# A change to a kernel

A Trainium2 kernel in raw Bass. Each change is traced through the code before it is run; then its result is given, and at the end why.

## The inputs

From the reference program:

~~~python
D_MODEL = 2048
BATCH = 1
SEQ = 256
DEPTH = 2
CHUNK = 64
N_MIXERS = 2
N_FOX = (DEPTH + 1) // 2
N_RWKV = DEPTH // 2
FOX_HEADS = 16
FOX_HEAD_DIM = D_MODEL // FOX_HEADS
Q_BLOCK = 128
RWKV_HEAD_DIM = 64
RWKV_HEADS = D_MODEL // RWKV_HEAD_DIM
DECAY_LORA = 96
AAA_LORA = 96
GATE_LORA = 256
D_FF = 5632
CONV_WIDTH = 3
NORM_EPS = 1e-6
GN_EPS = 64e-5
kernel_name = "hybrid_fox_rwkv7_convffn_adaln"
_drawn_inputs = setup_inputs
def setup_inputs(seed: int = 0) -> dict:
    key = jax.random.key(seed)
    ks = jax.random.split(key, 32)
    D, F, H, N = D_MODEL, D_FF, FOX_HEADS, RWKV_HEAD_DIM
    nrm = lambda k, shape, s: jax.random.normal(k, shape, jnp.float32) * s
    return {
        "x": nrm(ks[0], (BATCH, SEQ, D), 1.0),
        "c": nrm(ks[1], (BATCH, D), 1.0),
        "mod_w": nrm(ks[2], (DEPTH, D, 6 * D), 0.5 * D ** -0.5),
        "mod_b": nrm(ks[3], (DEPTH, 6 * D), 0.01),
        "norm_g": 1.0 + nrm(ks[4], (DEPTH, 4, D), 0.05),
        "fox_w_in": nrm(ks[5], (N_FOX, D, 3 * D + H), D ** -0.5),
        "fox_b_f": jax.random.uniform(ks[6], (N_FOX, H), jnp.float32, 1.0, 5.0),
        "fox_w_out": nrm(ks[7], (N_FOX, D, D), D ** -0.5),
        "rwkv_mu": jax.random.uniform(ks[8], (N_RWKV, 6, D), jnp.float32),
        "rwkv_w0": jax.random.uniform(ks[9], (N_RWKV, D), jnp.float32, -6.0, -1.0),
        "rwkv_w1": nrm(ks[10], (N_RWKV, D, DECAY_LORA), D ** -0.5),
        "rwkv_w2": nrm(ks[11], (N_RWKV, DECAY_LORA, D), 0.1 * DECAY_LORA ** -0.5),
        "rwkv_a0": nrm(ks[12], (N_RWKV, D), 0.1),
        "rwkv_a1": nrm(ks[13], (N_RWKV, D, AAA_LORA), D ** -0.5),
        "rwkv_a2": nrm(ks[14], (N_RWKV, AAA_LORA, D), 0.1 * AAA_LORA ** -0.5),
        "rwkv_g1": nrm(ks[15], (N_RWKV, D, GATE_LORA), D ** -0.5),
        "rwkv_g2": nrm(ks[16], (N_RWKV, GATE_LORA, D), GATE_LORA ** -0.5),
        "rwkv_k_k": 0.85 + nrm(ks[17], (N_RWKV, D), 0.05),
        "rwkv_k_a": 1.0 + nrm(ks[18], (N_RWKV, D), 0.05),
        "rwkv_r_k": nrm(ks[19], (N_RWKV, RWKV_HEADS, N), 0.1),
        "rwkv_w_r": nrm(ks[20], (N_RWKV, D, D), D ** -0.5),
        "rwkv_w_k": nrm(ks[21], (N_RWKV, D, D), D ** -0.5),
        "rwkv_w_v": nrm(ks[22], (N_RWKV, D, D), D ** -0.5),
        "rwkv_w_o": nrm(ks[23], (N_RWKV, D, D), D ** -0.5),
        "rwkv_gn_w": 1.0 + nrm(ks[24], (N_RWKV, D), 0.05),
        "rwkv_gn_b": nrm(ks[25], (N_RWKV, D), 0.01),
        "ffn_w_in": nrm(ks[26], (DEPTH, D, 2 * F), D ** -0.5),
        "ffn_conv_w": nrm(ks[27], (DEPTH, CONV_WIDTH, 2 * F), CONV_WIDTH ** -0.5),
        "ffn_conv_b": nrm(ks[28], (DEPTH, 2 * F), 0.01),
        "ffn_w_out": nrm(ks[29], (DEPTH, F, D), F ** -0.5),
    }
def setup_inputs(seed=0):
    import zlib
    import numpy as np
    out = dict(_drawn_inputs(seed))
    spreads = {}
    factors = {'rwkv_w1': 8.0,
     'rwkv_w2': 8.0,
     'rwkv_a0': 4.289,
     'rwkv_a1': 4.235,
     'rwkv_a2': 4.248,
     'rwkv_gn_w': 4.083,
     'rwkv_gn_b': 8.0,
     'ffn_conv_b': 8.0}
    for name, (base, spread) in spreads.items():
        noise = np.random.default_rng([zlib.crc32(name.encode()), seed]).standard_normal(out[name].shape)
        drawn = base * np.exp(spread * noise) if base else spread * noise
        out[name] = __import__('jax').numpy.asarray(drawn.astype(out[name].dtype))
    for name, factor in factors.items():
        out[name] = (out[name] * factor).astype(out[name].dtype)
    return out
~~~

## The kernel

This version passes the check below. Parts that the changes do not touch are left out, as marked.

~~~python
import math
from contextlib import ExitStack
import numpy as np
import concourse.bass as bass
from concourse import mybir
F32 = mybir.dt.float32
F32R = mybir.dt.float32r
I32 = mybir.dt.int32
ALU = mybir.AluOpType
ACT = mybir.ActivationFunctionType
AX_X = mybir.AxisListType.X
ds = bass.ds
P = 128
D = 2048
S = 256
FF = 5632
KT = D // P
FT = FF // P
TT = S // P
SLAB = 256
NSLAB = D // SLAB
HEADS = 16
LORA = 96
HD = 64
CH = S // HD
# ... lines 26 to 35 left out
C_CONVW = 544
C_CONVB = C_CONVW + 6 * 2 * FT
C_ALL = C_CONVB + 2 * 2 * FT
MODT = 96
# ... lines 40 to 116 left out
class Steps:
# ... lines 118 to 120 left out
    def inc(self, name):
        n = self.next - len(self.first)
        due = self.first[self.next] if n < 0 else self.names[n % len(self.names)]
        assert due == name, (due, name)
        self.next += 1
        return self.sem, 1
    def at(self, name, i=0):
        if name in self.first:
            return self.sem, self.first.index(name) + 1
        return self.sem, i * len(self.names) + (len(self.first) + self.names.index(name) + 1)
    def ended(self, i):
        assert self.first
        return self.sem, i * len(self.names) + len(self.first)
def at_start(i, n):
    return isinstance(i, int) and i == 0 and n <= 0
# ... lines 136 to 142 left out
def trunk(nc, a, out):
# ... lines 144 to 154 left out
    ph_chunk = Phase(8, "m" * KT, gemv=2)
# ... lines 156 to 161 left out
    with ctx:
# ... lines 163 to 167 left out
        O_XS = O_X + 4 * KT * S
        O_RAW = O_XS + 8 * KT * S
        O_HI = O_RAW + NR * 4096
        O_LO = O_HI + NH * 4096
        O_ACT = O_LO + NH * 4096
        O_SMALL = O_ACT + 8 * FT * S
        def at(name, offset, shape, dt=F32):
            n = 4
            for s in shape[1:]:
                n *= s
            return nc.alloc_sbuf_tensor_at(name, shape, dt, offset=offset), offset + n
# ... lines 179 to 204 left out
        rs = take(small, "rs", [P, S])
# ... lines 206 to 243 left out
        rk, _ = at("rk", O_ACT, [P, KT, 2, S])
        O_V = O_ACT + 8 * KT * S
        O_HB = O_V + 8 * KT * S
        vfm, _ = at("vfm", O_V, [P, KT, S])
# ... lines 248 to 252 left out
        ta = take(r, "ta", [LORA, S])
# ... lines 254 to 257 left out
        r1 = [O_XS, O_RAW]
        r2 = [O_HI, O_ACT]
        r3 = [O_V + 4 * KT * S, o_hb_end]
        U = [P, 2, S]
        sig = take(r1, "sig", [P, 2, 2, S])
        dec = take(r1, "dec", U)
        kkr = take(r1, "kkr", U)
        sqk = take(r1, "sqk", U)
        tmpa = take(r1, "tmpa", U)
        kp = take(r1, "kp", U)
        pinv = take(r1, "pinv", U)
        bneg = take(r1, "bneg", U)
        zsb = take(r1, "zsb", [P, 2, CH, HD])
        lnm = take(r1, "lnm", [P, 2, CH, HD])
        pcum = take(r1, "pcum", [P, 2, CH, HD + 1])
        csum = take(r1, "csum", [P, 2 * CH * HD])
        keep = take(r1, "keep", [P, 2 * CH * HD])
        khat, vloc = pinv, tmpa
# ... lines 276 to 278 left out
        gate = [take(r2, f"gate{q}", U) for q in range(2)]
        bonv = [take(r2, f"bonv{q}", U) for q in range(2)]
# ... lines 281 to 284 left out
        lw = take(r3, "lw", [P, 4, SLAB])
        yc = take(r3, "yc", U)
        sqy = take(r3, "sqy", U)
        ysb = take(r3, "ysb", U)
        pend = [take(small, f"pend{q}", [P, 2, CH]) for q in range(2)]
# ... lines 290 to 292 left out
        nr8 = take(r1, "nr8", [P, 8])
        sd8 = take(r1, "sd8", [P, 8])
        nrb = take(small, "nrb", [P, 8, HD])
        sdb = take(r3, "sdb", [P, 8, HD])
# ... lines 297 to 301 left out
        ps = [duo[b // 2][:, b % 2, :] for b in range(4)]
# ... lines 303 to 306 left out
        eps = [con[:, K_EPS:K_EPS + 1], con[:, K_EPS + 1:K_EPS + 2]]
# ... lines 308 to 318 left out
        def steps(name, names, first=""):
            return Steps(sem(name), names, first)
# ... lines 321 to 339 left out
        at_a = steps("at_a", "e00 e01 e10 e11 hi0 hi1")
        up = [dict(a1=steps(f"up{n}_a1", "t0 t1 g"), a2=steps(f"up{n}_a2", "t0 t1 hi"),
                   s1=steps(f"up{n}_s1", "side"), s2=steps(f"up{n}_s2", "side"),
                   u1=steps(f"up{n}_u1", "u"), u2=steps(f"up{n}_u2", "u"),
                   v1=steps(f"up{n}_v1", "p0 p1 c0 c1"), v2=steps(f"up{n}_v2", "p0 p1 c0 c1 prod lo"),
                   z=steps(f"up{n}_z", "zero")) for n in range(2)]
        lo_a = steps("lo_a", "tw ta tg")
        mix_zero = steps("mix_zero", "zero")
# ... lines 348 to 357 stand in the diff
        pr_v = steps("pr_v", "ub0 arb0 lk0 ub1 arb1 lk1 ln tb "
                     + " ".join(f"u{n}p{p}" for n in range(1, LEVELS) for p in range(2)), "hka nka hw0 one keep cz cst pone")
        sc_pe = steps("sc_pe", " ".join(f"rhs{c} sa{c} m{c} y{c}" for c in range(CH - 1)) + f" rhs{CH - 1} sa{CH - 1} "
                      f"y{CH - 1} mean var vx")
        sc_a = steps("sc_a", " ".join(f"rhs{c} sa{c}" for c in range(CH)) + " y sqy sd hi")
        sc_v = steps("sc_v", "st0a st0b " + " ".join(f"sp{c}a sp{c}b st{c}a st{c}b" for c in range(1, CH - 1))
                     + " yc rd rs yn gn0 gn1 bo o lo", "first")
        fin_pe = steps("fin_pe", " ".join(f"x{n}" for n in range(8)))
# ... lines 366 to 377 left out
        def flat(t):
            return t[:, :, :].rearrange("p a s -> p (a s)")
# ... lines 380 to 402 left out
        def waited(engine):
            engine.nop(nofuse=True)
# ... lines 405 to 416 left out
        def _(sp):
# ... lines 418 to 480 left out
            sp.wait_ge(*norm[2]["a"].at("hi7"))
            sp.dma_start(lvl[:, :, :], a["consts"][:, K_LEVEL:K_LEVEL + LEVELS * P].rearrange(
                "p (l s) -> p l s", l=LEVELS)).then_inc(lvl_in, 16)
            def lora_second(i):
                sp.dma_start(lw[0:LORA, 0, :], a["rwkv_w2"][0][:, ds(i * SLAB, SLAB)]).then_inc(lw_in, 16)
                sp.dma_start(lw[0:LORA, 1, :], a["rwkv_a2"][0][:, ds(i * SLAB, SLAB)]).then_inc(lw_in, 16)
                sp.dma_start(lw[:, 2:4, :], a["rwkv_g2"][0].rearrange("(k p) n -> p k n", p=P)[
                    :, :, ds(i * SLAB, SLAB)]).then_inc(lw_in, 16)
            def gemv_pieces(i, ks):
                for k in ks:
                    slot = ph_chunk.raw(k)
                    if not at_start(i, k - NR + 1):
                        sp.wait_ge(gemv_used, i * (KT // 2) + ((k - NR) // 2 + 1))
                    u, kt = divmod(2 * k, KT)
                    sp.dma_start(slots[slot].rearrange("p (k n) -> p k n", k=2),
                                 mod_w[1][:, kt:kt + 2, ds(i * 1024 + (32 * P + u * 512), 512)]).then_inc(raw_in[slot], 16)
# ... lines 497 to 507 stand in the diff
            sp.wait_ge(gemv_used, ph_chunk.iters * KT // 2)
            out_pieces(ph_rwkv_out, w_o, 4)
            up_pieces(1)
            out_pieces(ph_down[1], w_down[1], DOWN_PIECES)
            for n in range(8):
                sp.wait_ge(*fin_a.at(f"x{n}"))
                cols = slice((n // 2) * 4 * P, (n // 2 + 1) * 4 * P)
                sp.dma_start(out[0].rearrange("(t p) d -> p t d", p=P)[:, n % 2, cols],
                             xout[:, n % 2, cols]).then_inc(out_done, 16)
            sp.wait_ge(out_done, 16 * 8)
        @block.gpsimd
        def _(pool):
            def sum_squares(n):
                o = outp[n]
                for s in range(NSLAB - 1):
                    pool.wait_ge(*o["a"].at("sq", s))
                    src = sq[:, 2 * s:2 * s + 2, :].rearrange("p t s -> p (t s)")
                    if s == 0:
                        pool.tensor_copy(sqsum[:, :], src).then_inc(*o["g"].inc("add"))
                    else:
                        pool.wait_ge(*o["g"].at("add", s - 1))
                        pool.tensor_tensor(sqsum[:, :], sqsum[:, :], src, ALU.add).then_inc(*o["g"].inc("add"))
            sum_squares(0)
            sum_squares(1)
            def products(i, q):
                t0, g_ = i * 2, hd_g
                if at_start(i, 0):
# ... lines 535 to 542 stand in the diff
                pool.tensor_copy(pcol[:, 3, :], col[:, ds(t0 + C_RK, 2)]).then_inc(*g_.inc("c3"))
                pool.tensor_copy(kkr[:, :, :], rk[:, ds(t0, 2), 1, :]).then_inc(*g_.inc("k"))
                pool.wait_ge(*g_.at("k", i))
                waited(pool)
                for p in range(2):
                    pool.tensor_scalar(kkr[:, p, :], kkr[:, p, :], pcol[:, 0, p:p + 1], None,
                                       ALU.mult).then_inc(*g_.inc(f"kk{p}"))
                pool.wait_ge(*g_.at("kk1", i))
                pool.tensor_tensor(sqk[:, :, :], kkr[:, :, :], kkr[:, :, :], ALU.mult).then_inc(*g_.inc("sqk"))
                for p in range(2):
                    pool.wait_ge(*hd_a.at(f"sa{p}", i))
                    waited(pool)
                    pool.tensor_scalar(tmpa[:, p, :], sig[:, 1, p, :], pcol[:, 1, p:p + 1], pcol[:, 2, p:p + 1],
                                       ALU.mult, ALU.add).then_inc(*g_.inc(f"t{p}"))
                pool.wait_ge(*g_.at("t1", i))
# ... lines 558 to 572 stand in the diff
            products(1, 1)
            with pool.Fori(1, ph_chunk.iters // 2) as i2:
                products(i2 * 2, 0)
                products(i2 * 2 + 1, 1)
# ... lines 577 to 579 left out
        def _(sc):
# ... lines 581 to 615 left out
            def out_proj(n, ph, per_slab, following=None):
                o = outp[n]
                def result(i, s):
                    slab = i * 4 + s
                    sc.wait_ge(w_used, ph.weight(i, (s + 1) * per_slab - 1))
                    src = ps[s][:, :].rearrange("p (m t) -> p m t", m=2)
# ... lines 622 to 671 left out
            def fox_q(i):
                sc.wait_ge(w_used, ph_fox.weight(i, 3))
                sc.activation(qf[:, :, :], ps[0][:, :].rearrange("p (m t) -> p m t", m=2), ACT.Copy,
                              scale=float(P) ** -0.5).then_inc(*fx_a.inc("q"))
# ... lines 676 to 722 left out
            def up_proj(n):
# ... lines 724 to 728 left out
                def taps(i, half, steps_):
                    sc.wait_ge(*s["u2" if half else "u1"].at("u", i))
                    for m in range(2):
                        c = i * 2 + (half * FT + m)
                        sc.activation(vb[:, 2 * half + m, :], ub[:, 2 * half + m, 2:S + 2], ACT.Identity,
                                      bias=col[:, ds(c + (C_CONVB + 2 * FT * n), 1)],
                                      scale=col[:, ds(c + (C_CONVW + 2 * FT * (3 * n + 2)), 1)]).then_inc(
# ... lines 736 to 832 left out
            def sigmoids(i):
                t0 = i * 2
                sc.wait_ge(*hd_pe.at("lora", i))
                for b, nm in enumerate(("sw", "sa")):
# ... lines 837 to 856 stand in the diff
                    if turn:
                        sc.wait_ge(*sc_pe.at(name, n_))
                        sc.activation((rhs_s if name[0] == "r" else sa)[:, :, :].rearrange("p a s -> p (a s)"),
                                      bank[:, 0:2 * HD], ACT.Copy).then_inc(*sc_a.inc(name))
                def tokens_out(name, dst, b):
                    if prep:
# ... lines 863 to 865 left out
                def z_out(n):
                    if prep:
                        for p in range(2):
                            sc.wait_ge(*pr_pe.at(f"z{n}p{p}", i))
                            sc.activation(zsb[:, p, :, :].rearrange("p c s -> p (c s)"), ps[p][:, 0:S],
                                          ACT.Copy).then_inc(*pr_a.inc(f"z{n}p{p}"))
                def gemv_result(u):
                    if prep:
                        sc.wait_ge(gemv_used, i * (KT // 2) + 4 * (u + 1))
                        sc.activation(mfin[:, 0:512], ps[7][:, :], ACT.Copy).then_inc(gemv_out, 1)
# ... lines 876 to 878 left out
                out("sa0", ps[5])
                tokens_out("k", ktok, 3)
                for c in range(1, CH):
                    out(f"rhs{c}", ps[4])
                    out(f"sa{c}", ps[5])
# ... lines 884 to 909 stand in the diff
            x_hi(3)
            up_proj(1)
            out_proj(3, ph_down[1], DOWN_PIECES)
            for n in range(8):
# ... lines 914 to 917 left out
        def _(v):
# ... lines 919 to 943 left out
            def adaln_out(ph, i, u=0):
                n = unit_cols[ph] // P
                t = i * (n * ph.units) + (unit_tile0[ph] + u * n)
                v.wait_ge(mod_summed, ph.unit(i, u))
                v.tensor_tensor(mod[:, ds(t, n)], pmod[:, 0:n], col[:, ds(t + C_MODB, n)], ALU.add).then_inc(mod_written, 1)
# ... lines 949 to 973 left out
            def x_norm(n):
                s = norm[n]
                layer, which = divmod(n, 2)
                scale = MODT * layer + 3 * KT * which + KT
# ... lines 978 to 1221 left out
            for j in range(3):
# ... lines 1223 to 1227 left out
                def rkv_body(i, first):
                    def both(what):
# ... lines 1230 to 1243 left out
            v.tensor_tensor(ncol[:, :], ncol[:, :], hka[:, :], ALU.add).then_inc(*pr_v.inc("nka"))
            v.tensor_scalar(hw0[:, :, :], col[:, C_W0:C_W0 + 2 * KT].rearrange("p (b t) -> p b t", b=2), 0.5, None,
                            ALU.mult).then_inc(*pr_v.inc("hw0"))
            v.memset(keep[:, :], 1.0).then_inc(*pr_v.inc("one"))
            v.wait_ge(*pr_v.at("one"))
            v.memset(keep[:, :].rearrange("p (c s) -> p c s", s=HD)[:, :, 0:1], 0.0).then_inc(*pr_v.inc("keep"))
            v.memset(cst[:, :, :], 0.0).then_inc(*pr_v.inc("cz"))
            v.wait_ge(*pr_v.at("cz"))
            v.tensor_copy(cst[:, :, 0], cact[:, :]).then_inc(*pr_v.inc("cst"))
            v.memset(pcum[:, :, :, 0:1], 1.0).then_inc(*pr_v.inc("pone"))
            v.nop().then_inc(*sc_v.inc("first"))
            def decays(i, q):
                c_ = hd_v
                if at_start(i, 0):
                    v.wait_ge(*pr_v.at("pone"))
                v.wait_ge(*hd_a.at("sw1", i))
                v.tensor_scalar(sig[:, 0, :, :], sig[:, 0, :, :], 0.5, 0.5, ALU.mult, ALU.add).then_inc(*c_.inc("sig"))
                v.wait_ge(*c_.at("sig", i))
                v.tensor_tensor_scan(csum[:, :], keep[:, :], sig[:, 0, :, :].rearrange("p a s -> p (a s)"), 0.0,
# ... lines 1263 to 1270 stand in the diff
                v.reciprocal(nr8[:, :], nr8[:, :]).then_inc(*c_.inc("nr"))
                v.wait_ge(*c_.at("nr", i))
# ... lines 1273 to 1280 stand in the diff
            def decay_r(i, q):
                c_, t0 = hd_v, i * 2
                for p in range(2):
                    last = v.tensor_tensor(rr[q][:, p, :, 1, :],
                                           rk[:, ds(t0 + p, 1), 0, :].rearrange("p a (c s) -> p (a c) s", s=HD),
                                           pcum[:, p, :, 1:HD + 1], ALU.mult)
                last.then_inc(*c_.inc("r1"))
            def bonus(i, q):
                v.wait_ge(*hd_pe.at("bon", i))
                v.tensor_tensor(bonv[q][:, :, :], ps[5][:, :].rearrange("p (m t) -> p m t", m=2),
                                vfm[:, ds(i * 2, 2), :], ALU.mult).then_inc(*hd_v.inc("bonv"))
            def b_k(i):
                c_ = hd_v
                v.wait_ge(*hd_g.at("t1", i))
                v.wait_ge(*c_.at("r1", i))
                v.scalar_tensor_tensor(bneg[:, :, :], sig[:, 1, :, :], 1.0, kkr[:, :, :], ALU.add, ALU.mult).then_inc(
                    *c_.inc("kka"))
                v.wait_ge(*c_.at("kka", i))
                v.wait_ge(*hd_a.at("pinv", i))
                v.scalar_tensor_tensor(flat(bneg), flat(bneg), -0.5, flat(pinv), ALU.mult, ALU.mult).then_inc(
                    *c_.inc("bneg"))
                v.wait_ge(*c_.at("bneg", i))
                v.wait_ge(*hd_g.at("kp", i))
                v.tensor_tensor(flat(khat), flat(kp), flat(pinv), ALU.mult).then_inc(*c_.inc("khat"))
            def chunk_head(i, q):
                decays(i, q)
# ... lines 1307 to 1312 stand in the diff
                def decayed(c):
                    if not turn:
                        return
                    v.wait_ge(*sc_v.at(f"st{c - 1}b", n_))
                    for p in range(2):
                        v.tensor_scalar(std[:, p, :], st[:, c % 2, p, :], pend[w][:, p, c:c + 1], None,
                                        ALU.mult).then_inc(*sc_v.inc(f"sp{c}" + "ab"[p]))
                def state(c):
                    if not turn:
                        return
                    if c:
                        v.wait_ge(*sc_v.at(f"sp{c}b", n_))
                    v.wait_ge(*sc_pe.at(f"m{c}", n_))
                    if c == 0:
                        for p in range(2):
                            v.tensor_scalar(st[:, 1, p, :], ps[4][:, P + p * HD:P + p * HD + HD],
                                            pend[w][:, p, 0:1], None, ALU.mult).then_inc(*sc_v.inc("st0" + "ab"[p]))
# ... lines 1330 to 1334 left out
                def masked(p):
                    if not prep:
                        return
                    bank = ps[p][:, :].rearrange("p (c u s) -> p c u s", c=CH, u=2)
# ... lines 1339 to 1344 left out
                    v.tensor_tensor(arb[q][:, p, :, :], bank[:, :, 1, :], mask(K_MBK + HD, CH), ALU.mult).then_inc(
                        *pr_v.inc(f"arb{p}"))
                    v.wait_ge(*pr_pe.at(f"pk{p}", i))
                    v.tensor_tensor(lka[q][:, p, :, :, :].rearrange("p c u s -> p c (u s)"),
                                    ps[2 + p][:, :].rearrange("p (c s) -> p c s", c=CH),
                                    con[:, K_MBK:K_MBK + P].unsqueeze(1).broadcast_to([P, CH, P]),
                                    ALU.mult).then_inc(*pr_v.inc(f"lk{p}"))
                def doubled(n, p):
                    if not prep:
                        return
                    v.wait_ge(*pr_pe.at(f"u{n}p{p}", i))
                    waited(v)
                    if n == LEVELS - 1:
                        v.copy_predicated(ut[q][:, p, :, 0, :], level(n, 0, CH),
                                          ps[2 + p][:, :].rearrange("p (c u s) -> p c u s", c=CH, u=2)[:, :, 0, :]
                                          ).then_inc(*pr_v.inc(f"u{n}p{p}"))
                    else:
                        v.copy_predicated(
# ... lines 1363 to 1370 stand in the diff
                state(1)
                decayed(2)
                masked(1)
                state(2)
                if prep:
                    v.wait_ge(*pr_pe.at("ln", i))
                    both = ps[0][:, :].rearrange("p (c s) -> p c s", s=HD)
                    v.tensor_tensor(lnm[:, :, :, :].rearrange("p a c s -> p (a c) s"), both, mask(K_ML, 2 * CH),
# ... lines 1379 to 1434 stand in the diff
            x_norm(3)
            up_proj(1)
            out_proj(3, ph_down[1])
        @block.tensor
        def _(pe):
            def slab(ph, i, w0_, n, bank, src, tokens=False, ready=None, only=None):
# ... lines 1441 to 1475 left out
            def adaln_sum(ph, i, u=0):
                if ph is ph_chunk:
                    pe.wait_ge(gemv_out, 2 * i + (u + 1))
                else:
                    pe.wait_ge(raw_done, ph.done(i, ph.m_at[u * KT + KT - 1]))
                if not at_start(i, ph.unit0 + u):
                    pe.wait_ge(mod_written, ph.unit(i, u - 1))
                n = unit_cols[ph] // P
                for t in range(n):
                    last = pe.matmul(pmod[:, t:t + 1], mfin[:, t * P:t * P + P], ones[:, 0:1], start=True, stop=True,
                                     skip_group_check=True)
                last.then_inc(mod_summed, 1)
# ... lines 1488 to 1606 left out
            for j, (w0_, nw_) in enumerate(((0, 2), (2, 2))):
                for q in range(nw_):
# ... lines 1609 to 1611 left out
                    for k in range(8):
                        kt = 8 * q + k
                        for h, (w_, s_) in enumerate(((whi, 0), (whi, 1), (wlo, 0))):
                            wk = w_[:, ph_lora.half(w), :, :].rearrange("p k n -> p (k n)")[:, k * LORA:(k + 1) * LORA]
                            last = pe.matmul(ps[4 + j][0:LORA, 0:S], wk, mix_to(j)[:, kt, s_, :], start=kt == 0 and h == 0,
# ... lines 1617 to 1619 left out
            for j in range(3):
                with pe.Fori(0, 4) as i:
                    paired_slab(ph_rkv[j], i, 0, 0, mix_to(3 + j), ready=lambda r_: mix_lo.at("lo", 8 * (3 + j) + r_))
                    paired_slab(ph_rkv[j], i, 4, 2, mix_to(3 + j))
# ... lines 1624 to 1649 stand in the diff
                    for t in range(TT):
                        last = small_mm(bank[:, p * S + t * P:p * S + t * P + P],
                                        src[:, 4 * p + 2 * t:4 * p + 2 * t + 2, :].rearrange("p a s -> p (a s)"), ident)
                last.then_inc(*name)
            def gemv(i, u, b):
                if b == 0 and not at_start(i, ph_chunk.unit0 + u):
                    pe.wait_ge(mod_written, ph_chunk.unit(i, u - 1))
                for k in (8 * u + 2 * b, 8 * u + 2 * b + 1):
                    pe.wait_ge(raw_in[ph_chunk.raw(k)], ph_chunk.landed(i, k))
                waited(pe)
                for k in (8 * u + 2 * b, 8 * u + 2 * b + 1):
                    for e in range(2):
                        kt = (2 * k + e) % KT
                        g = kt % 4
                        last = pe.matmul(ps[7][32 * g:32 * g + 32, :], cst[:, kt, :],
                                         slots[ph_chunk.raw(k)][:, 512 * e:512 * e + 512], start=b == 0, stop=b == 3,
# ... lines 1666 to 1684 stand in the diff
            def chunk_lap(i, q, prep=True, turn=True, ahead=True):
                c_, n_, w = pr_pe, i - 1, 1 - q
                def turned(name, bank, src, *ready):
                    for r_ in ready:
                        pe.wait_ge(*r_)
                    waited(pe)
# ... lines 1691 to 1695 left out
                    last_.then_inc(*c_.inc(name))
                def by_kk_r(name, bank, src, p, *ready):
                    for r_ in ready:
                        pe.wait_ge(*r_)
                    waited(pe)
# ... lines 1701 to 1748 left out
                def z_mm(n):
                    if not prep:
                        return
                    for p in range(2):
                        pe.wait_ge(*(pr_v.at("tb", i) if n == 1 else pr_v.at(f"u{n - 1}p{p}", i)))
                        waited(pe)
                        for c in range(CH):
                            for h in heads:
                                last_ = small_mm(ps[p][h, c * HD:(c + 1) * HD], lnm[h, p, c, :],
                                                 ut[q][h, p, c, 0, :])
                        last_.then_inc(*c_.inc(f"z{n}p{p}"))
                def u_mm(n):
                    if not prep:
                        return
                    for p in range(2):
                        pe.wait_ge(*pr_a.at(f"z{n}p{p}", i))
                        waited(pe)
                        for c in range(CH):
                            for h in heads:
                                last_ = small_mm(ps[2 + p][h, c * P:c * P + HD], ut[q][h, p, c, 1, :], zsb[h, p, c, :])
                                if n < LEVELS - 1:
                                    last_ = small_mm(ps[2 + p][h, c * P + HD:(c + 1) * P], zsb[h, p, c, :],
# ... lines 1771 to 1784 stand in the diff
                    turned("ktok", ps[3], khat, hd_v.at("khat", i))
                state_y(0)
                rhs(1)
                if prep:
                    by_kk_r("pb0", ps[0], bneg, 0)
                solve(1)
                if prep:
                    by_kk_r("pk0", ps[2], khat, 0, pr_a.at("bt", i))
# ... lines 1793 to 1803 left out
                if prep:
                    pe.wait_ge(*pr_v.at("arb0", i))
                    waited(pe)
                    for p in range(2):
                        for c in range(CH):
                            for h in heads:
                                last = small_mm(ps[0][h, (p * CH + c) * HD:(p * CH + c + 1) * HD],
                                                rr[q][h, p, c, 0, :], bneg[h, p, c * HD:(c + 1) * HD])
                    last.then_inc(*c_.inc("ln"))
                solve(3)
# ... lines 1814 to 1861 stand in the diff
            up_proj(1)
            out_proj(3, ph_down[1], DOWN_PIECES, up[1]["v2"].at("lo", UP_ITERS - 1))
            for n in range(8):
                pe.wait_ge(*outp[3]["v"].at(f"x{n // 2}"))
# ... lines 1866 to 1888 left out
~~~

## The check

Each version is built for the chip and then run in the instruction-level simulator with its race detector on. The run must end, and the outputs must be finite and agree with the reference within bounds. A version can fail by a data race, a semaphore race, a deadlock, NaN or inf, wrong values, a read of memory that it has not written, or a refusal by the build. The simulator fills memory that was never written with NaN and refuses most reads of bytes that still belong to an earlier tile.

## Change 1, to the kernel above

~~~diff
--- before.py
+++ after.py
@@ -348,10 +348,10 @@
         mix_now, mix_sum, mix_hi, mix_lo = (steps(f"mix_{n}", n) for n in ("now", "sum", "hi", "lo"))
         rk_a = [steps(f"rk_a{n}", "s0 s1") for n in range(3)]
         rk_v = [steps(f"rk_v{n}", "s0 s1") for n in range(3)]
-        hd_pe = steps("hd_pe", "lora n2 nx bon")
-        hd_a = steps("hd_a", "sw0 sw1 sa0 sa1 pc pinv gate nrm")
-        hd_v = steps("hd_v", "sig cs pend nmx nr nrc kkn r0 r1 bonv kka bneg khat")
-        hd_g = steps("hd_g", "c0 c1 c2 c3 k kk0 kk1 sqk t0 t1 kp rk rk0 rk1 v ui")
+        hd_pe = steps("hd_pe", "lora lg n2 nx bon")
+        hd_a = steps("hd_a", "sw0 sw1 sa0 sa1 nrm pc pinv gate")
+        hd_v = steps("hd_v", "sig cs nmx nr nrc pend kkn r0 r1 kka bneg khat bonv")
+        hd_g = steps("hd_g", "c0 c1 c2 c3 k kk0 kk1 sqk t0 t1 kp v rk rk0 rk1 ui")
         pr_pe = steps("pr_pe", "vtok btok ktok pb0 pk0 pb1 pk1 ln "
                       + " ".join(f"z{n}p0 z{n}p1 u{n}p0 u{n}p1" for n in range(1, LEVELS)))
         pr_a = steps("pr_a", "vt bt kt " + " ".join(f"z{n}p{p}" for n in range(1, LEVELS) for p in range(2)))
@@ -497,11 +497,11 @@
             sp.wait_ge(w_used, ph_rkv[2].weight(3, 7))
             lora_second(0)
             for i in range(2):
-                sp.wait_ge(*hd_pe.at("lora", i))
+                sp.wait_ge(*hd_pe.at("lg", i))
                 lora_second(i + 1)
                 gemv_pieces(i, range(KT))
             with sp.Fori(2, ph_chunk.iters - 1) as i:
-                sp.wait_ge(*hd_pe.at("lora", i))
+                sp.wait_ge(*hd_pe.at("lg", i))
                 lora_second(i + 1)
                 gemv_pieces(i, range(KT))
             gemv_pieces(ph_chunk.iters - 1, range(KT))
@@ -535,8 +535,6 @@
                     pool.wait_ge(*pr_v.at("pone"))
                 else:
                     pool.wait_ge(*pr_pe.at("ln", i - 1))
-                if not at_start(i, 0) and not at_start(i - 1, 0):
-                    pool.wait_ge(*sc_v.at("yc", i - 2))
                 pool.tensor_copy(pcol[:, 0, :], col[:, ds(t0 + C_KK, 2)]).then_inc(*g_.inc("c0"))
                 pool.tensor_copy(pcol[:, 1, :], hka[:, ds(t0, 2)]).then_inc(*g_.inc("c1"))
                 pool.tensor_copy(pcol[:, 2, :], ncol[:, ds(t0, 2)]).then_inc(*g_.inc("c2"))
@@ -558,15 +556,17 @@
                 waited(pool)
                 pool.tensor_tensor(kp[:, :, :], tmpa[:, :, :], rk[:, ds(t0, 2), 1, :], ALU.mult).then_inc(*g_.inc("kp"))
                 pool.wait_ge(*g_.at("kp", i))
-                pool.wait_ge(*hd_v.at("cs", i))
                 waited(pool)
+                pool.tensor_copy(vloc[:, :, :], vfm[:, ds(t0, 2), :]).then_inc(*g_.inc("v"))
                 pool.tensor_tensor(dec[:, :, :], kp[:, :, :], rk[:, ds(t0, 2), 0, :], ALU.mult).then_inc(*g_.inc("rk"))
                 pool.wait_ge(*g_.at("rk", i))
                 waited(pool)
                 for p in range(2):
                     pool.tensor_scalar(dec[:, p, :], dec[:, p, :], pcol[:, 3, p:p + 1],
                                        None, ALU.mult).then_inc(*g_.inc(f"rk{p}"))
-                pool.tensor_copy(vloc[:, :, :], vfm[:, ds(t0, 2), :]).then_inc(*g_.inc("v"))
+                if not at_start(i, 0) and not at_start(i - 1, 0):
+                    pool.wait_ge(*sc_v.at("yc", i - 2))
+                    waited(pool)
                 pool.tensor_copy(ut[q][:, :, :, :, :].rearrange("p a c u s -> p (a c u) s"),
                                  i64.unsqueeze(1).broadcast_to([P, 2 * CH * 2, HD])).then_inc(*g_.inc("ui"))
             products(0, 0)
@@ -837,20 +837,25 @@
                     for p in range(2):
                         sc.activation(sig[:, b, p, :], ps[4 + b][:, p * S:p * S + S], ACT.Tanh,
                                       bias=hw0[:, b, ds(t0 + p, 1)], scale=0.5).then_inc(*hd_a.inc(f"{nm}{p}"))
-            def norms(i, q, again):
+            def key_norm(i):
+                sc.wait_ge(*hd_pe.at("n2", i))
+                sc.activation(nr8[:, :], ps[5][:, 0:8], ACT.Sqrt).then_inc(*hd_a.inc("nrm"))
+            def decay_products(i):
                 sc.wait_ge(*hd_v.at("cs", i))
                 sc.activation(pairs(pcum)[:, :, 1:HD + 1], csum[:, :].rearrange("p (c s) -> p c s", s=HD), ACT.Exp,
                               scale=DECAY_RATE).then_inc(*hd_a.inc("pc"))
                 sc.activation(flat(pinv), csum[:, :], ACT.Exp, scale=-DECAY_RATE).then_inc(*hd_a.inc("pinv"))
+            def gates(i, q, again):
+                sc.wait_ge(*hd_pe.at("lg", i))
                 if again:
                     sc.wait_ge(*sc_v.at("o", i - 2))
                 sc.activation(flat(gate[q]), ps[6][:, :], ACT.Copy).then_inc(*hd_a.inc("gate"))
-                sc.wait_ge(*hd_pe.at("n2", i))
-                sc.activation(nr8[:, :], ps[4][:, 0:8], ACT.Sqrt).then_inc(*hd_a.inc("nrm"))
             def chunk_head(i, q):
                 sc.wait_ge(*pr_v.at("pone"))
                 sigmoids(i)
-                norms(i, q, False)
+                key_norm(i)
+                decay_products(i)
+                gates(i, q, False)
             def chunk_lap(i, q, prep=True, turn=True, ahead=True):
                 n_ = i - 1
                 def out(name, bank):
@@ -884,26 +889,31 @@
                 if turn:
                     sc.wait_ge(*sc_pe.at(f"y{CH - 1}", n_))
                     sc.activation(flat(ysb), ps[6][:, :], ACT.Copy).then_inc(*sc_a.inc("y"))
+                if ahead:
+                    sigmoids(i + 1)
                 z_out(1)
                 if turn:
                     sc.wait_ge(*sc_v.at("yc", n_))
                     sc.activation(sqy[:, :, :], yc[:, :, :], ACT.Square).then_inc(*sc_a.inc("sqy"))
+                z_out(2)
+                gemv_result(0)
+                if ahead:
+                    key_norm(i + 1)
+                if turn:
                     sc.wait_ge(*sc_pe.at("var", n_))
-                    sc.activation(sd8[:, :], ps[5][:, 0:8], ACT.Sqrt, bias=eps[1], scale=1.0 / HD).then_inc(
+                    sc.activation(sd8[:, :], ps[5][:, 8:16], ACT.Sqrt, bias=eps[1], scale=1.0 / HD).then_inc(
                         *sc_a.inc("sd"))
-                gemv_result(0)
-                z_out(2)
-                if ahead:
-                    sigmoids(i + 1)
                 z_out(3)
                 if ahead:
-                    norms(i + 1, 1 - q, turn)
+                    decay_products(i + 1)
                 z_out(4)
+                gemv_result(1)
+                z_out(5)
+                if ahead:
+                    gates(i + 1, 1 - q, turn)
                 if turn:
                     sc.wait_ge(*sc_v.at("o", n_))
                     sc.activation(act[:, ds(n_ * 2, 2), 0, :], yc[:, :, :], ACT.Copy).then_inc(*sc_a.inc("hi"))
-                gemv_result(1)
-                z_out(5)
             chunk_laps(sc, chunk_head, chunk_lap)
             out_proj(2, ph_rwkv_out, 4, ph_up[1])
             x_squares(3, lambda g: outp[2]["v"].at(f"x{g}"))
@@ -1263,8 +1273,6 @@
                                      ALU.mult, ALU.add).then_inc(*c_.inc("cs"))
             def kk_norm(i, q):
                 c_ = hd_v
-                v.wait_ge(*hd_a.at("pc", i))
-                v.tensor_copy(pend[q][:, :, :], pcum[:, :, :, HD]).then_inc(*c_.inc("pend"))
                 v.wait_ge(*hd_a.at("nrm", i))
                 v.tensor_scalar(nr8[:, :], nr8[:, :], 1e-12, None, ALU.max).then_inc(*c_.inc("nmx"))
                 v.wait_ge(*c_.at("nmx", i))
@@ -1273,8 +1281,10 @@
                 v.tensor_copy(nrb[:, :, :], nr8[:, :].unsqueeze(2).broadcast_to([P, 8, HD])).then_inc(*c_.inc("nrc"))
             def kk_r(i, q):
                 c_ = hd_v
+                v.wait_ge(*hd_a.at("pc", i))
+                v.tensor_copy(pend[q][:, :, :], pcum[:, :, :, HD]).then_inc(*c_.inc("pend"))
                 v.wait_ge(*hd_pe.at("nx", i))
-                v.tensor_tensor(flat(kkr), flat(kkr), ps[4][:, :], ALU.mult).then_inc(*c_.inc("kkn"))
+                v.tensor_tensor(flat(kkr), flat(kkr), ps[5][:, :], ALU.mult).then_inc(*c_.inc("kkn"))
                 v.wait_ge(*c_.at("kkn", i))
                 v.tensor_tensor(rr[q][:, :, :, 0, :].rearrange("p a c s -> p (a c) s"), chunks(kkr),
                                 pairs(pcum)[:, :, 0:HD], ALU.mult).then_inc(*c_.inc("r0"))
@@ -1307,6 +1317,7 @@
                 kk_norm(i, q)
                 kk_r(i, q)
                 decay_r(i, q)
+                b_k(i)
                 bonus(i, q)
             def chunk_lap(i, q, prep=True, turn=True, ahead=True):
                 n_, w = i - 1, 1 - q
@@ -1363,8 +1374,6 @@
                             ut[q][:, p, :, :, :].rearrange("p c u s -> p c (u s)"),
                             lvl[:, n, :].bitcast(I32).unsqueeze(1).broadcast_to([P, CH, P]),
                             ps[2 + p][:, :].rearrange("p (c s) -> p c s", c=CH)).then_inc(*pr_v.inc(f"u{n}p{p}"))
-                if prep:
-                    b_k(i)
                 state(0)
                 decayed(1)
                 masked(0)
@@ -1379,56 +1388,59 @@
                                     ALU.mult).then_inc(*pr_v.inc("ln"))
                     v.copy_predicated(ut[q][:, :, :, 1, :].rearrange("p a c s -> p (a c) s"), level(0, 1, 2 * CH),
                                       both).then_inc(*pr_v.inc("tb"))
+                if ahead:
+                    decays(i + 1, w)
+                doubled(1, 0)
+                doubled(1, 1)
                 if turn:
                     v.wait_ge(*sc_pe.at("mean", n_))
                     v.scalar_tensor_tensor(flat(yc), ps[4][:, :], -1.0 / HD, flat(ysb), ALU.mult, ALU.add).then_inc(
                         *sc_v.inc("yc"))
-                doubled(1, 0)
-                doubled(1, 1)
+                doubled(2, 0)
+                doubled(2, 1)
+                if prep:
+                    adaln_out(ph_chunk, i, 0)
+                if ahead:
+                    kk_norm(i + 1, w)
                 if turn:
                     v.wait_ge(*sc_a.at("sd", n_))
                     v.reciprocal(sd8[:, :], sd8[:, :]).then_inc(*sc_v.inc("rd"))
                     v.wait_ge(*sc_v.at("rd", n_))
                     v.tensor_copy(sdb[:, :, :], sd8[:, :].unsqueeze(2).broadcast_to([P, 8, HD])).then_inc(
                         *sc_v.inc("rs"))
+                doubled(3, 0)
+                doubled(3, 1)
+                if turn:
                     v.wait_ge(*sc_pe.at("vx", n_))
-                    v.tensor_tensor(flat(yc), flat(yc), ps[5][:, :], ALU.mult).then_inc(*sc_v.inc("yn"))
-                doubled(2, 0)
+                    v.tensor_tensor(flat(yc), flat(yc), ps[4][:, :], ALU.mult).then_inc(*sc_v.inc("yn"))
+                if ahead:
+                    kk_r(i + 1, w)
+                    decay_r(i + 1, w)
+                doubled(4, 0)
+                doubled(4, 1)
+                if ahead:
+                    b_k(i + 1)
                 if turn:
                     v.wait_ge(*sc_v.at("yn", n_))
                     for p in range(2):
                         v.tensor_scalar(yc[:, p, :], yc[:, p, :], col[:, ds(n_ * 2 + (C_GNW + p), 1)],
                                         col[:, ds(n_ * 2 + (C_GNB + p), 1)], ALU.mult, ALU.add).then_inc(
                                             *sc_v.inc(f"gn{p}"))
-                doubled(2, 1)
+                doubled(5, 0)
+                doubled(5, 1)
                 if turn:
                     v.wait_ge(*sc_v.at("gn1", n_))
                     v.tensor_tensor(flat(yc), flat(yc), flat(bonv[w]), ALU.add).then_inc(*sc_v.inc("bo"))
                     v.wait_ge(*sc_v.at("bo", n_))
                     v.tensor_tensor(flat(yc), flat(yc), flat(gate[w]), ALU.mult).then_inc(*sc_v.inc("o"))
+                if ahead:
+                    bonus(i + 1, w)
                 if prep:
-                    adaln_out(ph_chunk, i, 0)
-                if ahead:
-                    decays(i + 1, w)
-                doubled(3, 0)
-                doubled(3, 1)
-                if ahead:
-                    kk_norm(i + 1, w)
-                    kk_r(i + 1, w)
-                doubled(4, 0)
-                doubled(4, 1)
-                if ahead:
-                    decay_r(i + 1, w)
+                    adaln_out(ph_chunk, i, 1)
                 if turn:
                     v.wait_ge(*sc_a.at("hi", n_))
                     v.tensor_tensor(act[:, ds(n_ * 2, 2), 1, :], yc[:, :, :],
                                     act[:, ds(n_ * 2, 2), 0, :].bitcast(F32), ALU.subtract).then_inc(*sc_v.inc("lo"))
-                if ahead:
-                    bonus(i + 1, w)
-                doubled(5, 0)
-                doubled(5, 1)
-                if prep:
-                    adaln_out(ph_chunk, i, 1)
             chunk_laps(v, chunk_head, chunk_lap)
             out_proj(2, ph_rwkv_out, ph_up[1])
             x_root(3)
@@ -1624,26 +1636,30 @@
             pe.wait_ge(*lo_a.at("tg"))
             def small_mm(dst, lhs, rhs, start=True, stop=True):
                 return pe.matmul(dst, lhs, rhs, start=start, stop=stop, skip_group_check=True)
-            def loras(i, again):
+            def loras(i):
                 pe.wait_ge(lw_in, i * 48 + 48)
-                if again:
-                    pe.wait_ge(*sc_v.at("yn", i - 2))
                 for p in range(2):
                     small_mm(ps[4][:, p * S:p * S + S], lw[0:LORA, 0, p * P:p * P + P], tw[:, :])
-                    small_mm(ps[5][:, p * S:p * S + S], lw[0:LORA, 1, p * P:p * P + P], ta[:, :])
+                    last = small_mm(ps[5][:, p * S:p * S + S], lw[0:LORA, 1, p * P:p * P + P], ta[:, :])
+                last.then_inc(*hd_pe.inc("lora"))
+            def lora_gate(i, again):
+                if again:
+                    pe.wait_ge(*sc_a.at("y", i - 2))
+                for p in range(2):
                     for k in range(2):
                         last = small_mm(ps[6][:, p * S:p * S + S], lw[:, 2 + k, p * P:p * P + P], tg[:, k, :],
                                         k == 0, k == 1)
-                last.then_inc(*hd_pe.inc("lora"))
+                last.then_inc(*hd_pe.inc("lg"))
             def wide(bank, src, name):
                 for p in range(2):
                     last = small_mm(bank[:, p * S:p * S + S], blk, src[:, p, :])
                 last.then_inc(*name)
-            def compact(bank, src, name):
+            def compact(bank, at, src, name):
                 both = con[:, K_BLK:K_BLK + P].rearrange("p (h s) -> p h s", h=2)[:, :, 0]
                 for p in range(2):
                     for t in range(TT):
-                        last = small_mm(bank[:, 4 * p + 2 * t:4 * p + 2 * t + 2], src[:, p, t * P:t * P + P], both)
+                        last = small_mm(bank[:, at + 4 * p + 2 * t:at + 4 * p + 2 * t + 2],
+                                        src[:, p, t * P:t * P + P], both)
                 last.then_inc(*name)
             def spread_out(bank, src, name):
                 for p in range(2):
@@ -1666,19 +1682,21 @@
                                          skip_group_check=True, tile_position=(0, 32 * g))
                 last.then_inc(gemv_used, 1)
             def kk_norms(i):
-                pe.wait_ge(*hd_a.at("sw1", i))
+                pe.wait_ge(*hd_a.at("sa1", i))
                 pe.wait_ge(*hd_g.at("sqk", i))
-                compact(ps[4], sqk, hd_pe.inc("n2"))
+                compact(ps[5], 0, sqk, hd_pe.inc("n2"))
             def kk_spread(i):
                 pe.wait_ge(*hd_v.at("nrc", i))
                 waited(pe)
-                spread_out(ps[4], nrb, hd_pe.inc("nx"))
+                spread_out(ps[5], nrb, hd_pe.inc("nx"))
             def bonuses(i):
                 pe.wait_ge(*hd_g.at("rk1", i))
+                pe.wait_ge(*hd_v.at("kkn", i))
                 wide(ps[5], dec, hd_pe.inc("bon"))
             def chunk_head(i, q):
                 pe.wait_ge(*pr_v.at("pone"))
-                loras(i, False)
+                loras(i)
+                lora_gate(i, False)
                 kk_norms(i)
                 kk_spread(i)
                 bonuses(i)
@@ -1771,14 +1789,14 @@
                                                      ut[q][h, p, c, 1, :])
                         last_.then_inc(*c_.inc(f"u{n}p{p}"))
                 if prep:
-                    pe.wait_ge(*pr_v.ended(i))
                     pe.wait_ge(*hd_v.at("bonv", i))
                     turned("vtok", ps[1], vloc, hd_g.at("v", i))
                 else:
-                    pe.wait_ge(*pr_v.ended(i))
                     pe.wait_ge(*sc_v.ended(n_))
                 rhs(0)
+                pe.wait_ge(*pr_v.ended(i))
                 if prep:
+                    pe.wait_ge(*hd_a.at("gate", i))
                     turned("btok", ps[2], bneg, hd_v.at("bneg", i))
                 solve(0)
                 if prep:
@@ -1814,48 +1832,52 @@
                 if prep:
                     gemv(i, 0, 2)
                 state_y(3)
+                if ahead:
+                    loras(i + 1)
+                z_mm(1)
                 if prep:
                     gemv(i, 0, 3)
-                z_mm(1)
+                if ahead:
+                    lora_gate(i + 1, turn)
+                u_mm(1)
                 if turn:
                     pe.wait_ge(*sc_a.at("y", n_))
+                    if ahead:
+                        pe.wait_ge(*hd_a.at("sw1", i + 1))
                     wide(ps[4], ysb, sc_pe.inc("mean"))
-                u_mm(1)
+                z_mm(2)
+                if ahead:
+                    kk_norms(i + 1)
+                if prep:
+                    adaln_sum(ph_chunk, i, 0)
+                u_mm(2)
                 if turn:
                     pe.wait_ge(*sc_a.at("sqy", n_))
-                    compact(ps[5], sqy, sc_pe.inc("var"))
-                z_mm(2)
-                if turn:
-                    pe.wait_ge(*sc_v.at("rs", n_))
-                    waited(pe)
-                    spread_out(ps[5], sdb, sc_pe.inc("vx"))
-                if ahead:
-                    loras(i + 1, turn)
-                u_mm(2)
-                if prep:
-                    adaln_sum(ph_chunk, i, 0)
+                    compact(ps[5], 8, sqy, sc_pe.inc("var"))
                 z_mm(3)
                 if prep:
                     gemv(i, 1, 0)
                 u_mm(3)
+                if turn:
+                    pe.wait_ge(*sc_v.at("rs", n_))
+                    waited(pe)
+                    spread_out(ps[4], sdb, sc_pe.inc("vx"))
                 if ahead:
-                    kk_norms(i + 1)
+                    kk_spread(i + 1)
+                z_mm(4)
                 if prep:
                     gemv(i, 1, 1)
-                z_mm(4)
-                if ahead:
-                    kk_spread(i + 1)
+                u_mm(4)
                 if prep:
                     gemv(i, 1, 2)
-                u_mm(4)
                 if ahead:
                     bonuses(i + 1)
+                z_mm(5)
                 if prep:
                     gemv(i, 1, 3)
-                z_mm(5)
+                u_mm(5)
                 if prep:
                     adaln_sum(ph_chunk, i, 1)
-                u_mm(5)
             chunk_laps(pe, chunk_head, chunk_lap)
             out_proj(2, ph_rwkv_out, 4, sc_v.ended(8))
             x_sum(3)
~~~

### Trace

1. Hunks in order.
- Step names: `hd_pe` gains `lg`; `hd_a`, `hd_v`, `hd_g` are reordered.
- SP waits on `lg` instead of `lora` before reloading `lw` and the gemv slots.
- Pool `products`: the `yc` wait moves from the start to before the `ut[q]` fill, the `cs` wait goes, and the `vloc` copy moves ahead of the writes to `dec`.
- ACT: `norms` is split into `key_norm` (reads `ps[5]`), `decay_products` and `gates`. The lap order changes, and `sd` reads `ps[5][:, 8:16]`.
- V: `pend` moves into `kk_r`, `kkn` reads `ps[5]`, `b_k` moves into the preceding lap, `yn` reads `ps[4]`, and the lap is reordered.
- PE: `loras` is split and its `yn` wait goes; `lora_gate` waits `y`. `compact` gets a column. n2, nx, var and bon use bank 5; mean and vx use bank 4. `pr_v.ended` moves behind `rhs(0)`.

2. Do the increments follow the lists?
- ACT head and lap: sw0 sw1 sa0 sa1, nrm, pc, pinv, gate. This matches.
- V: sig cs, nmx nr nrc, pend kkn r0, r1, kka bneg khat, bonv. This matches in head and lap.
- Pool: kp, v, rk, rk0, rk1, ui. This matches.
- PE: lora, lg, n2, nx, bon. This matches.
- `sc_v` keeps yc rd rs yn gn0 gn1 bo o lo, and `sc_a` keeps y sqy sd hi.
No assertion in `inc` fires.

3. Can a middle lap, i=3 (n_=2, ahead 4), stall?
- PE posts lora(4) after `state_y(3)`. ACT, past y(2), runs sigmoids(4) and then z1. V runs decays(4) on sw1 and then u1. PE reaches mean with y(2) and sw1(4) met.
- kk_norms(4) needs sa1(4) and sqk(4); Pool's start needs only ln(3).
- adaln_sum needs `gemv_out`. ACT posts it after sqy(2) and z2, and sqy needs yc(2), which needs mean.
- gemv(3,1,0) needs `mod_written`, which V posts after `doubled(2,1)`. u_mm(3) needs z3, behind nrm and sd; var is already issued. vx needs rs(2), issued before `doubled(3,0)`.
- bonuses needs kkn(4), which V issues before `doubled(4,0)`. z_out(5) sits behind `gemv_result(1)`, whose count of 8 comes from gemv(3,1,3), before `u_mm(5)`. `gates` waits o(2), which V posts after `doubled(5,1)`.
No cycle appears. Lap 0 has `turn` false and simply drops the n_ waits; the last lap has no ahead part.

4. Pool's moved waits, with products(4) during lap 3. The start waits ln(3). PE has by then consumed vtok(3), bneg(3) and khat(3), so `vloc`, `kkr` and `kp` have no readers left. `dec` was last read by bon(3), earlier in PE order. `ut[0]` was used by the solves of turn 2 in lap 3, and `pool.wait_ge(*sc_v.at("yc", i - 2))` waits yc(2), behind y3. No printed access ties `dec` to `cs`. The copy into `vloc` follows a wait on `kp`, the reader of `tmpa`.

5. Buffers that are now written earlier.
- `sig` is rewritten by sigmoids(4) after lora(4). PE already waited bneg(3) and khat(3), so kka(3) and the t reads are over.
- `csum`: cs(4) follows `b_k(3)`, which waited pinv(3).
- `pinv`, alias `khat`: ACT waits cs(4). V issues that behind the wait on pr_pe ln(3), which PE posts after the pk products.
- `bneg`: kka(4) is behind `doubled(4,1)`, long after ln(3).
- `rr[w]`: r0(4) needs nx(4), behind y3.
- `gate[w]` has the wait on o(2), and `bonv[w]` is rewritten behind V's wait on bo(2), the instruction that reads it.
These close.

6. `rhs(0)` ahead of `pr_v.ended(i)`: in a prep lap the preceding wait is bonv(i). V issues it after `doubled(5, 1)` of the lap before, and V is strict FIFO. In the last lap `sc_v.ended(n_)` stands there. `vtok` writes `ps[1]`, whose last reader z5p1 was awaited in `u_mm(5)`. `btok` writes `ps[2]`, still behind `ended`. The body of `rhs` is left out.

7. Bank 4 in lap 3: loras(4) writes it, and ACT reads sw0 and sw1. mean follows `hd_a.at("sw1", i + 1)`, then V reads for yc. vx waits rs(2), which is later in V than yc, then V reads for yn. The next `rhs(0)` waits bonv(4), behind yn. Bank 4 is chained. Bank 6: `lora_gate` waits y(2), and the gate read is awaited before btok.

8. Bank 5 in lap 3: loras(4), then ACT sa0 and sa1. `kk_norms` waits sa1 and writes columns 0:8, n2(4). ACT then runs `sc.activation(nr8[:, :], ps[5][:, 0:8], ACT.Sqrt)` after n2. The next PE writer of this bank is `compact(ps[5], 8, sqy, sc_pe.inc("var"))`. Is it ordered after that read?
- PE between n2 and var: adaln_sum waits `gemv_out`, and ACT posts that before `key_norm(i + 1)`.
- `u_mm(2)` waits z2p0 and z2p1, also earlier on ACT.
- var itself waits `sc_a.at("sqy", n_)`, earlier still.
No wait on nrm, or on anything V does after nrm, lies before var. The first such wait on PE is rs(2) or nrc(4), both after var.

9. Does the column split save it? The bytes are disjoint, 0:8 against 8:16, and `start=True` clears only written-bits, so the values survive. But both accesses cover all partitions of the same 2 KiB bank. The Trainium skill's PSUM page says a TensorE write and a ScalarE read in one bank and quadrant at once is a collision even on disjoint columns, and must be guarded by bank. It is also near in time: ACT reaches nrm straight after `gemv_result(0)`, which is what released PE through adaln_sum into `u_mm(2)` and var.

10. The rest of bank 5: the sd read of 8:16 is followed by vx on bank 4 after rs, and kk_spread waits nrc, later in V than nrm and followed on PE after rs, so sd is over. bonuses waits kkn. The next solve comes after bonv. The head has no var. Laps with both turn and ahead, from lap 1 on, carry the unguarded pair.

11. SP: `lw` is reloaded after lg(i), which follows lora(i) on PE, so both readers are over.

12. Weighing: orders, counts, liveness and byte hazards close. What remains is the write of var into bank 5 beside the read of nrm. No semaphore orders the two, though they share no bytes. If the detector judges by bank, it reports this first, in lap 1. If it judges by bytes only, the version should run through with right values. The forecast is a PSUM bank conflict, with real doubt over the granularity.

Verdict before the run: it fails with a data race (chance of passing: 45 in 100).

### Result

The version failed with a data race.

~~~text
PsumBankConflict: PSUM bank conflict (core 0): PE WRITE(ps5) and the earlier Activation READ(ps5) both use PSUM bank 5, partitions 0-31, and nothing orders them: the earlier instruction is Activation instruction #1110 and engine PE is only synchronized with Activation instructions through #1109.
Prior Instruction I-4177 : ACT Activation wait:S[hd_pe]>=R[Activation_tmp_4174] out=[dt.float32@nr8_151_set:[[8, 128], [1, 8]]] in=[dt.float32@ps5_set:[[512, 128], [1, 8]], 0, 1, 0] func=ActivationFunctionType.Sqrt  update:S[hd_a]++1
Current Instruction I-13652 :  PE Matmult wait:S[sc_a]>=R[PE_tmp_13649] out=[dt.float32@ps5_set+8:[[512, 128], [1, 2]]] in=[dt.float32@con_58_set+256:[[644, 128], [64, 2]], dt.float32@sqy_144_set:[[512, 128], [1, 128]]] start_tensor_calc=True stop_tensor_calc=True tile_size=(128, 128) tile_position=(0, 0) 
~~~

## Trying a fix

Steps 8 and 9 found this: I-4177 is `nrm` reading `ps[5][:, 0:8]`, I-13652 the first `var` matmul at column 8. PE knows Activation through #1109; #1110 is that read. PE needs a wait on `nrm` of `i + 1` before `var`, only where `ahead` holds.

~~~diff
--- before.py
+++ after.py
@@ -1853,4 +1853,6 @@
                 u_mm(2)
                 if turn:
+                    if ahead:
+                        pe.wait_ge(*hd_a.at("nrm", i + 1))
                     pe.wait_ge(*sc_a.at("sqy", n_))
                     compact(ps[5], 8, sqy, sc_pe.inc("var"))
~~~

The wait puts the bank 5 read before `var`. It cannot stall: ACT reaches `nrm` through `sqy`, `z_out(2)` and `gemv_result(0)`, and PE has issued their producers and n2 before `u_mm(2)`. No count changes, and the last lap has no such read. The remaining risk is a second conflict, hidden so far, in a left-out body such as `rhs` or `solve`; the other printed hand-overs of banks 4, 5 and 6 are guarded. Chance of passing: 82 in 100.

The patched version passed the check.

The run confirms that `nrm` was the one missing order that the check could see; nothing was run on a chip. The patch cures the fault. PE gives up overlap: `var`, `z_mm(3)` and `gemv(i, 1, 0)` now stay behind the `nrm` read, which `u_mm(3)` already followed through `z3p0`. The code shows another place, untested: `var` and its `sd` read in `ps[4]`, where `sqy` already orders `var` after the `yc` read.

## Why change 1 failed

The rule is the one on the Trainium skill's PSUM page: accesses by two engines to one bank and quadrant must be ordered, whatever the columns. Before the change `n2` and `nrm` used `ps[4]`, whose next PE write, `spread_out(ps[4], nrb, ...)`, waited `nrc`, which V posts after `nrm`. A chip is exposed too: an overlap raises `PSUM_COLLISION` and can corrupt the read. Whether the two overlap there is not run.

The trace in hindsight. The forecast was right, by the real cause: step 8 found the missing order and step 9 the shared bank.

Step 8 is incomplete: it counts only waits on nrm and on what V does after it. `u_mm(3)` comes sooner than rs(2) and waits `z3p0`, which ACT posts after `nrm`, so that wait already covers the read. It still lies after `var`, so the finding stands. Nor could `var` move behind it: ACT waits `var` for `sd` before it posts `z3p0`, and the lap would stall.

The doubt in step 12, bank or bytes, is settled: the detector judges by bank and partitions. "in lap 1" in step 12 is confirmed: the message names no lap, but counting Activation's instructions through the kernel puts #1110 at the `nrm` of lap 1. Step 6 left the body of `rhs` open because its lines are left out. The passing run of the patched version supports that and the other closures in the simulator only.

To carry over. When a change packs two small results into different columns of one PSUM bank, check that every two accesses to that bank and quadrant by different engines are ordered, reads and writes alike; here it was a PE write after another engine's read of the neighbouring columns. A wait on an earlier instruction of that engine, here `sqy` or `gemv_out`, does not cover a read issued after it.
